# A change to a kernel

A Trainium2 kernel in raw Bass. Each change is traced through the code before it is run; then its result is given, and at the end why.

## The inputs

From the reference program:

~~~python
D_MODEL = 1024
BATCH = 1
SEQ = 256
DEPTH = 1
A_HEADS = 8
A_HEAD_DIM = 64
A_WIDTH = A_HEADS * A_HEAD_DIM
DILATED_PATTERNS = ((128, 1), (512, 4), (2048, 16))
BAND_BLOCK = 128
B_HEADS = 4
QK_NOPE_DIM = 128
QK_ROPE_DIM = 64
QK_HEAD_DIM = QK_NOPE_DIM + QK_ROPE_DIM
V_HEAD_DIM = 128
Q_LORA_RANK = 256
KV_LORA_RANK = 256
B_WIDTH = B_HEADS * V_HEAD_DIM
ROPE_THETA = 10000.0
Q_BLOCK = 128
MIX_WIDTH = A_WIDTH + B_WIDTH
IN_PROJ_WIDTH = 3 * A_WIDTH + Q_LORA_RANK + KV_LORA_RANK + QK_ROPE_DIM
NUM_BUCKETS = 32
MAX_DISTANCE = 2048
N_EXPERTS = 32
TOP_K = 4
D_FF = D_MODEL
SWIGLU_LIMIT = 7.0
SWIGLU_ALPHA = 1.702
EXPERT_BLOCK = 256
RMS_EPS = 1e-6
kernel_name = 'hybrid_dilated_mla_moe_block'
_drawn_inputs = setup_inputs
def setup_inputs(seed: int = 0) -> dict:
    key = jax.random.key(seed)
    ks = jax.random.split(key, 20)
    f32 = jnp.float32
    def nrm(k, shape, scale):
        return jax.random.normal(k, shape, f32) * scale
    def gain(k, shape):
        return 1.0 + 0.02 * jax.random.normal(k, shape, f32)
    L = DEPTH
    return {
        'x': nrm(ks[0], (BATCH, SEQ, D_MODEL), 1.0),
        'attn_norm_g': gain(ks[1], (L, D_MODEL)),
        'w_in': nrm(ks[2], (L, D_MODEL, IN_PROJ_WIDTH), D_MODEL ** -0.5),
        'a_q_norm_g': gain(ks[3], (L, A_HEAD_DIM)),
        'a_k_norm_g': gain(ks[4], (L, A_HEAD_DIM)),
        'rel_bias': nrm(ks[5], (NUM_BUCKETS, A_HEADS), 0.5),
        'q_a_norm_g': gain(ks[6], (L, Q_LORA_RANK)),
        'w_q_b': nrm(ks[7], (L, Q_LORA_RANK, B_HEADS * QK_HEAD_DIM), Q_LORA_RANK ** -0.5),
        'kv_a_norm_g': gain(ks[8], (L, KV_LORA_RANK)),
        'w_kv_b': nrm(ks[9], (L, KV_LORA_RANK, B_HEADS * (QK_NOPE_DIM + V_HEAD_DIM)), KV_LORA_RANK ** -0.5),
        'b_q_norm_g': gain(ks[10], (L, QK_HEAD_DIM)),
        'b_k_norm_g': gain(ks[11], (L, QK_HEAD_DIM)),
        'w_out': nrm(ks[12], (L, MIX_WIDTH, D_MODEL), MIX_WIDTH ** -0.5),
        'ffn_norm_g': gain(ks[13], (L, D_MODEL)),
        'router_w': nrm(ks[14], (L, D_MODEL, N_EXPERTS), D_MODEL ** -0.5),
        'router_b': nrm(ks[15], (L, N_EXPERTS), 0.01),
        'w_gate_up': nrm(ks[16], (L, N_EXPERTS, D_MODEL, 2 * D_FF), D_MODEL ** -0.5),
        'b_gate_up': nrm(ks[17], (L, N_EXPERTS, 2 * D_FF), 0.02),
        'w_down': nrm(ks[18], (L, N_EXPERTS, D_FF, D_MODEL), D_FF ** -0.5),
        'b_down': nrm(ks[19], (L, N_EXPERTS, D_MODEL), 0.02),
    }
def setup_inputs(seed=0):
    import zlib
    import numpy as np
    out = dict(_drawn_inputs(seed))
    spreads = {}
    factors = {'attn_norm_g': 3.108,
     'a_q_norm_g': 2.935,
     'a_k_norm_g': 6.662,
     'q_a_norm_g': 4.427,
     'b_q_norm_g': 3.984,
     'b_k_norm_g': 4.424,
     'b_gate_up': 5.194,
     'b_down': 21.341,
     'kv_a_norm_g': 3.209,
     'ffn_norm_g': 2.863,
     'router_b': 10.185}
    for name, (base, spread) in spreads.items():
        noise = np.random.default_rng([zlib.crc32(name.encode()), seed]).standard_normal(out[name].shape)
        drawn = base * np.exp(spread * noise) if base else spread * noise
        out[name] = jnp.asarray(drawn.astype(out[name].dtype))
    for name, factor in factors.items():
        out[name] = (out[name] * factor).astype(out[name].dtype)
    return out
~~~

## The kernel

This version passes the check below. Parts that the changes do not touch are left out, as marked.

~~~python
from contextlib import ExitStack
import numpy as np
import concourse.bass as bass
from concourse import mybir
F32 = mybir.dt.float32
BF16 = mybir.dt.bfloat16
I32 = mybir.dt.int32
ALU = mybir.AluOpType
ACT = mybir.ActivationFunctionType
AX = mybir.AxisListType.X
P = 128
SEQ, D = 256, 1024
TT = SEQ // P
KD = D // P
HALF = 512
# ... lines 16 to 22 left out
EXPERTS, TOP_K, FF = 32, 4, 1024
LIMIT, ALPHA = 7.0, 1.702
EPS = 1e-6
BUCKETS, MAX_DIST = 32, 2048
NEG = -1e30
LOW = -3e38
SLOT = 64
# ... lines 30 to 33 left out
NCHUNK, DCHUNK = 4, 2
def constants():
    eye = np.eye(P, dtype=np.float32)
    iota = np.tile(np.arange(1, 65, dtype=np.float32), (P, 1))
    before = np.triu(np.ones((P, P), np.float32), 1)
# ... lines 39 to 42 left out
    ang = np.arange(SEQ, dtype=np.float32)[:, None] * inv[None, :]
    cos, sin = np.cos(ang).astype(np.float32), np.sin(ang).astype(np.float32)
    cc = np.concatenate([cos, cos], 1).reshape(TT, P, ROPE).transpose(1, 0, 2).reshape(P, TT * ROPE)
    ss = np.concatenate([-sin, sin], 1).reshape(TT, P, ROPE).transpose(1, 0, 2).reshape(P, TT * ROPE)
    row = np.arange(P, dtype=np.float32)[:, None]
    slot_expert = np.tile(np.arange(EXPERTS, dtype=np.float32), (P, 1))
    eye3 = np.tile(np.eye(EXPERTS, dtype=np.float32), (4, 1))
    c_all = np.concatenate([eye, iota, eye3, causal, cc, ss, np.zeros((P, 128), np.float32), before, ones, row, slot_expert], 1)
    d = 255 - np.arange(384)
    df = np.maximum(d, 1).astype(np.float32)
    half = BUCKETS // 2
    log_b = half + (np.log(df / half) / np.float32(np.log(MAX_DIST / half)) * half).astype(np.int32)
    bucket = np.where(d < half, np.maximum(d, 0), np.minimum(log_b, BUCKETS - 1))
# ... lines 56 to 58 left out
    c_rel = np.concatenate([onehot, np.tile(lnc, (BUCKETS, 1))], 1)
    return np.ascontiguousarray(c_all, np.float32), np.ascontiguousarray(c_rel, np.float32)
C_SMALL = P + 64 + EXPERTS
C_ALL_W = C_SMALL + 2 * P + TT * ROPE * 2 + 128 + 2 * P + 1 + EXPERTS
class Steps:
    def __init__(self, sem, names):
        self.sem, self.names, self.next = sem, list(names), 0
        assert len(set(self.names)) == len(self.names)
    def at(self, name):
        return self.names.index(name) + 1
    def done(self, name, instruction):
# ... lines 70 to 75 stand in the diff
    with ExitStack() as ctx:
        def sb(name, shape, dt=F32):
            return ctx.enter_context(nc.sbuf_tensor(name, shape, dt))
        def sem(name):
            return ctx.enter_context(nc.semaphore(name))
        ring = sb("ring", [P, 2 * KD * 2 * FF])
# ... lines 82 to 87 stand in the diff
        work = sb("work", [P, 4352])
        ident = sb("ident", [P, P])[:, :]
        iota = sb("iota", [P, 64])[:, :]
        eye3 = sb("eye3", [P, EXPERTS])[:, :]
        b_gu = sb("b_gu", [P, HALF])[:, :]
# ... lines 93 to 97 left out
        onehot = sb("onehot", [P, 2, SLOT])
# ... lines 99 to 108 left out
        GT, y_flat, xe_flat, sel_flat, selG_flat, hT, gu_flat = (wcut(n) for n in (256, 1024, 1024, 256, 256, 512, 1024))
        assert w0 == 4352
        y_sb = y_flat.rearrange("p (h n) -> p h n", h=2)
        xeT = xe_flat.rearrange("p (k j) -> p k j", k=KD)
        sel = sel_flat.rearrange("p (t j) -> p t j", t=TT)
        selG = selG_flat.rearrange("p (t j) -> p t j", t=TT)
        g_sb, u_sb = gu_flat[:, 0:512], gu_flat[:, 512:1024]
        sqw = work[:, 0:1280]
        zeros = y_flat[:, 0:HALF]
# ... lines 118 to 121 left out
        hT_last = xe_flat[:, 0:512]
        w_router = hT[:, 0:256].rearrange("p (k e) -> p k e", k=KD)
        k_rot = hT[:, 256:384].rearrange("p (t r) -> p t r", t=TT)
        gq_rope, gk_rope = hT[:, 384:448], hT[:, 448:512]
# ... lines 126 to 128 left out
        before, ones = gu_flat[:, 640:768], gu_flat[:, 768:896]
# ... lines 130 to 132 left out
        def chunks_of(g, chunks=NCHUNK, groups=GROUPS):
# ... lines 134 to 170 left out
        mixT = [late[:, 6144 + t * D:6144 + (t + 1) * D].rearrange("p (k t) -> p k t", k=KD) for t in range(TT)]
        h2T = [flat.rearrange("p (k t) -> p k t", k=KD) for flat in (xe_flat, y_flat)]
# ... lines 173 to 203 left out
        rel_pos = [rcut(TT) for _ in range(2)]
        slot_gate = [rcut(TT) for _ in range(2)]
# ... lines 206 to 213 left out
        tdist = R[0:EXPERTS, 400:400 + MORE]
        tlow = R[0:EXPERTS, 440:440 + MORE]
        table = R[:, 480:480 + 3 * MORE]
        pairs = R[:, 560:561]
# ... lines 218 to 223 stand in the diff
        jobs += [(n, "act", n) for n in ("pC0", "pE0", "pK0")]
        jobs += [(f"xT1{g}", "dve", f"xT1{g}") for g in range(2)] + [(n, "act", n) for n in ("pC1", "pE1", "pK1")]
        jobs += [("gB", "dve", "gB"), ("cT0", "dve", "cT0")]
# ... lines 227 to 238 left out
        place_of = {(t, h): (n, j) for n, (t, hs) in heads_of.items() for j, h in enumerate(hs)}
        jobs += [(n, "dve", f"s{t}h{hs[-1]}") for n, (t, hs) in heads_of.items()]
# ... lines 241 to 247 left out
        ps_gate, ps_up, ps_a, ps_b = (bank[(len(jobs) + n) % 8] for n in range(4, 8))
        jobs += [(n, "dve", n if n[:4] != "rank" else f"posr{n[4]}") for n in tail]
        tail_done = ("oP00", "oP10", "hT00", "oP01", "hT10", "hT01", "oP11a", "lg0", "oP11b", "rank0", "oP11", "hT11", "lg1", "rank1")
        job_at = {n: i for i, (n, _, _) in enumerate(jobs)}
        def bank_of(name):
            return bank[bank_at[job_at[name]]]
        gate_of, up_of, down_of = (ps_gate, ps_a), (ps_up, ps_b), (ps_up, ps_a)
        y_acc = [[bank_of(f"oP{t}{h}") for h in range(2)] for t in range(TT)]
        pe_steps, dve_steps, act_steps, pool_steps = sem("pe_steps"), sem("dve_steps"), sem("act_steps"), sem("pool_steps")
        def first_home(k):
            ps, k0 = (ps_gate, 0) if k < 2 else (ps_a, 2) if k < 6 else (ps_b, 6)
            return ps, (k - k0) * PAIR
        PE = Steps(pe_steps, list(first_done) + [n for n, _, _ in jobs[:-len(tail)] if n not in first_done] + list(tail_done) + ["cnt", "cum", "gateT", "table"])
# ... lines 261 to 289 left out
        POOL = Steps(pool_steps,
                     ["half", "px0", "px1"]
# ... lines 292 to 294 left out
        ld = {n: sem("ld_" + n) for n in ("x0", "x0b", "x1", "g_attn", "gains", "ident", "const", "wCK0", "wCK1", "wCK2", "wCK3", "wCK4", "wCK6", "wQ", "wV", "lora", "rel", "small", "wout0", "wout1",
                                          "bias_a", "b_gu", "b_dn", "gain_pk")}
        st_rev, st_bias = sem("st_rev"), sem("st_bias")
# ... lines 298 to 304 stand in the diff
        xet_first_done, xet_first_ready = sem("xet_first_done"), sem("xet_first_ready")
        gu_first, gu_half = sem("gu_first"), sem("gu_half")
        gt_done, gt_ready = sem("gt_done"), sem("gt_ready")
        gate_ready, up_ready, upgate_ready = sem("gate_ready"), sem("up_ready"), sem("upgate_ready")
# ... lines 309 to 316 stand in the diff
            return t[:, c * (KD // NCHUNK):(c + n) * (KD // NCHUNK), :]
        def gu_dram(e, c, n=1):
# ... lines 319 to 326 stand in the diff
            return DN[b][:, c * (KD // DCHUNK):(c + 1) * (KD // DCHUNK), :]
        SLABS = ((0, 1), (1, 1), (2, 1), (3, 1), (4, 2), (6, 2))
        block = ctx.enter_context(nc.Block())
        @block.sync
        def _(sp):
            w_rows = w_in[0].rearrange("(k p) n -> p k n", p=P)
            w_out_rows = w_out[0].rearrange("(k p) n -> p k n", p=P)
            sp.dma_start(xs[:, 0, 0:HALF], x[0, 0:P, 0:HALF]).then_inc(ld["x0"], 16)
            sp.dma_start(xs[:, 0, HALF:D], x[0, 0:P, HALF:D]).then_inc(ld["x0b"], 16)
            for k, n in SLABS:
                sp.dma_start(w_ce[:, k:k + n], w_rows[:, k:k + n, C_COL:IN_W]).then_inc(ld[f"wCK{k}"], 16)
                sp.dma_start(w_k[:, k:k + n], w_rows[:, k:k + n, 512:1024]).then_inc(ld[f"wCK{k}"], 16)
                if k == 4:
                    sp.dma_start(xs[:, 1, :], x[0, P:SEQ, :]).then_inc(ld["x1"], 16)
            sp.dma_start(iota, c_all[:, P:P + 64]).then_inc(ld["const"], 16)
            sp.dma_start(eye3, c_all[:, P + 64:C_SMALL]).then_inc(ld["const"], 16)
            sp.dma_start(gu_flat[:, 0:C_ALL_W - C_SMALL], c_all[:, C_SMALL:]).then_inc(ld["const"], 16)
# ... lines 344 to 347 left out
            for j in range(4):
                sp.dma_start(b_raw[j * EXPERTS:(j + 1) * EXPERTS, :], b_gate_up[0][:, j * HALF:(j + 1) * HALF]).then_inc(ld["b_gu"], 16)
            sp.dma_start(w_out_sb[0], w_out_rows[:, :, 0:HALF]).then_inc(ld["wout0"], 16)
            sp.dma_start(w_out_sb[1], w_out_rows[:, :, HALF:D]).then_inc(ld["wout1"], 16)
            for g, done in ((3, "pE1"), (0, "pK1"), (1, "pQ1")):
                sp.wait_ge(pe_steps, PE.at(done))
                for c in chunks_of(g):
                    sp.dma_start(fill(GU[0], c), gu_dram(0, c)).then_inc(gu_loaded[0][c], 16)
            for g in range(GROUPS):
                if g == 0:
                    sp.wait_ge(dve_steps, DVE.at("max12"))
                if g == 2:
                    sp.wait_ge(pe_steps, PE.at("pV1"))
                    for c in chunks_of(2):
                        sp.dma_start(fill(GU[0], c), gu_dram(0, c)).then_inc(gu_loaded[0][c], 16)
                    sp.wait_ge(pe_steps, PE.at("vB1"))
                for c in chunks_of(g):
                    sp.dma_start(fill(GU[1], c), gu_dram(1, c)).then_inc(gu_loaded[1][c], 16)
            def first_down(b, c, k0, n):
                sp.dma_start(dn_fill(b, c)[:, k0:k0 + n, :], dn_dram(b, c)[:, k0:k0 + n, :]).then_inc(dn_loaded[b], 16)
# ... lines 368 to 386 left out
            def expert(slot):
                if isinstance(slot, int):
                    return slot
                return sp.value_load(slot_e[0:1, bass.ds(slot, 1)], min_val=0, max_val=EXPERTS - 1)
            def fetch_first():
                e = [expert(b + 2) for b in range(2)]
                for c in range(NCHUNK):
                    sp.wait_ge(gu_first, c + 1)
                    sp.dma_start(fill(GU[0], c)[:, 0:1, :], gu_dram(e[0], c)[:, 0:1, :]).then_inc(gu_half, 16)
                    sp.wait_ge(gu_used, c + 1)
                    sp.dma_start(fill(GU[0], c)[:, 1:2, :], gu_dram(e[0], c)[:, 1:2, :]).then_inc(gu_loaded[0][c - c % 2], 16)
                for c in range(NCHUNK):
                    sp.wait_ge(gu_used, NCHUNK + c + 1)
                    sp.dma_start(fill(GU[1], c), gu_dram(e[1], c)).then_inc(gu_loaded[1][c - c % 2], 16)
                for n in range(2 * DCHUNK):
                    b, c = n // DCHUNK, n % DCHUNK
                    sp.wait_ge(dn_used, n + 1)
                    sp.dma_start(dn_fill(b, c), dn_dram(e[b], c)).then_inc(dn_loaded[b], 16)
            def fetch(i, fine):
                e = [expert(i * 2 + (b + 2)) for b in range(2)]
                m = 1 if fine else 2
                for b in range(2):
                    for c in range(0, NCHUNK, m):
                        sp.wait_ge(gu_used, i * (2 * NCHUNK) + (b * NCHUNK + c + m))
                        sp.dma_start(fill(GU[b], c, m), gu_dram(e[b], c, m)).then_inc(gu_loaded[b][c - c % 2], 16)
                for b in range(2):
                    if fine:
                        for c in range(DCHUNK):
                            sp.wait_ge(dn_used, i * (2 * DCHUNK) + (b * DCHUNK + c + 1))
                            sp.dma_start(dn_fill(b, c), dn_dram(e[b], c)).then_inc(dn_loaded[b], 16)
                    else:
                        sp.wait_ge(dn_used, i * (2 * DCHUNK) + (b + 1) * DCHUNK)
# ... lines 419 to 433 stand in the diff
            sp.wait_ge(dve_steps, DVE.at("main_e"))
            with sp.Fori(1, FINE) as i:
                fetch(i, True)
# ... lines 437 to 448 stand in the diff
                n = job_at[name]
                last_here = [m for m in range(n) if bank_at[m] == bank_at[n]][-1:]
                for m in last_here:
                    _, engine, step = jobs[m]
# ... lines 453 to 460 left out
            keep_busy(HALF)
            keep_busy(3 * P)
            pe.wait_ge(ld["ident"], 16)
            pe.wait_ge(ld["g_attn"], 16)
            b = begin("gA")
            PE.done("gA", nc.tensor.transpose(b[:, 0:8], gr_a, ident[0:8, 0:8]))
            def turn_in(t):
                pe.wait_ge(ld[f"x{t}"], 16)
                for g in range(2):
# ... lines 470 to 472 left out
                    for j in range(4):
                        last = nc.tensor.transpose(b[:, j * P:(j + 1) * P], xs[:, t, (4 * g + j) * P:(4 * g + j + 1) * P], ident)
# ... lines 475 to 480 left out
            def latent(t):
                pe.wait_ge(dve_steps, DVE.at(f"cT{t}"))
                for name, k0, w, n0, n in (("qba", 0, wqb, 0, 384), ("qbb", 0, wqb, 384, 384), ("kva", 2, wkvb, 0, 512), ("kvb", 2, wkvb, 512, 512)):
                    b = begin(f"{name}{t}")
                    for k in range(2):
                        last = nc.tensor.matmul(b[:, 0:n], cT[:, k0 + k, t * P:(t + 1) * P], w[:, k, n0:n0 + n], start=k == 0, stop=k == 1)
                    PE.done(f"{name}{t}", last)
            def slab(t, k0, n, banks):
                pe.wait_ge(ld[f"wCK{k0}"], 32)
                for k in range(k0, k0 + n):
                    if k % 4 == 0:
                        pe.wait_ge(dve_steps, DVE.at(f"xT{t}{k // 4}"))
                    for name, w in ((f"pC{t}", w_ce[:, k, 0:CE_HALF]), (f"pE{t}", w_ce[:, k, CE_HALF:CE_W]), (f"pK{t}", w_k[:, k, :])):
                        last = nc.tensor.matmul(banks[name][:, 0:w.shape[-1]], xT[:, k, t * P:(t + 1) * P], w, start=k == 0, stop=k == KD - 1)
# ... lines 495 to 575 left out
            for g in range(3):
                pe.wait_ge(pool_steps, POOL.at(f"n0{g}"))
# ... lines 578 to 589 left out
            for g in range(6):
                if g < 2:
                    pe.wait_ge(pool_steps, POOL.at(f"n1{g}"))
                else:
                    pe.wait_ge(dve_steps, DVE.at(f"n1{g}"))
                turn(f"P1{g}", [prob[1][:, 2 * g + j // 2, (j % 2) * P:(j % 2 + 1) * P] for j in range(4)])
            def turned(h, kt):
# ... lines 597 to 630 left out
            def logits(t, ks, b):
                for k in ks:
                    if k % 4 == 0:
                        pe.wait_ge(dve_steps, DVE.at(f"hT{t}{k // 4}"))
# ... lines 635 to 662 left out
            def gather_first(blocks, t):
                for k in blocks:
                    ps, at = first_home(k)
                    last = nc.tensor.matmul(ps[:, at:at + PAIR], hn[:, t, k * P:(k + 1) * P], sel[:, t, :], start=False, stop=t == TT - 1,
                                            skip_group_check=True)
# ... lines 668 to 679 left out
            nc.tensor.matmul(ps_gate[:, 2 * PAIR:4 * PAIR], ident, hn[:, 0, 0:SEQ], start=False, stop=True, skip_group_check=True)
# ... lines 681 to 684 left out
            def scatter():
                for t in range(TT):
                    for h in range(2):
                        nc.tensor.matmul(y_acc[t][h][:, :], GT[:, t * P:(t + 1) * P], y_sb[:, h, :],
                                         start=False, stop=False, skip_group_check=True)
            def add_bias(b):
                for u, ps in enumerate((gate_of[b], up_of[b])):
                    for h in range(2):
                        rows = slice((2 * u + h) * EXPERTS, (2 * u + h + 1) * EXPERTS)
                        nc.tensor.matmul(ps[64 * h:64 * h + 64, :], onehot[rows, b, :], b_gu[rows, :], start=False, stop=False,
                                         tile_position=(rows.start, 64 * h))
            def half_columns(w, h):
                return w.rearrange("p (q h c) -> p q h c", h=2, c=4)[:, :, h, :]
            def gate_up_rows(b, rows):
                for k in rows:
                    for u, ps in enumerate((gate_of[b], up_of[b])):
                        for h in range(2):
                            last = nc.tensor.matmul(ps[64 * h:64 * h + 64, :], xeT[:, k, b * SLOT:(b + 1) * SLOT],
                                                    half_columns(GU[b][:, k, u * FF:(u + 1) * FF], h),
                                                    start=k == 0, stop=k == KD - 1)
                return last
            def gate_up_piece(b, c):
                gate_up_rows(b, range(c * KD // NCHUNK, (c + 1) * KD // NCHUNK)).then_inc(gu_used, 1)
            def gate_up(i, b, pieces, fine=False):
                for c in pieces:
                    if c % 2 == 0:
                        pe.wait_ge(gu_loaded[b][c], i * 32 + 16 if fine else (i + 4) * 16)
                    pe.wait_ge(xet_ready, i * 2 + (1 if c < NCHUNK // 2 else 2))
                    gate_up_piece(b, c)
            def gate_up_first(b, pieces):
                for c in pieces:
                    pe.wait_ge(gu_loaded[b][c], 16)
                    pe.wait_ge(xet_ready, 1 if c < NCHUNK // 2 else 2)
                    if b == 0:
                        gate_up_rows(0, range(2 * c, 2 * c + 1)).then_inc(gu_first, 1)
                        gate_up_rows(0, range(2 * c + 1, 2 * c + 2)).then_inc(gu_used, 1)
                    else:
# ... lines 722 to 728 stand in the diff
                pe.wait_ge(h_ready, n + 1)
                for c in range(4):
                    last = nc.tensor.transpose(ps_gate[:, c * P:(c + 1) * P], g_sb[:, c * P:(c + 1) * P], ident)
                last.then_inc(t_done, 1)
            def place_rows(i):
                pe.wait_ge(sel_ready, i * 2 + 1)
                pe.wait_ge(up_ready, i * 2 + 2)
                for t in range(TT):
                    last = nc.tensor.transpose(ps_b[:, t * P:(t + 1) * P], selG[:, t, :], ident)
                last.then_inc(gt_done, 1)
            def down(b):
                for c in range(DCHUNK):
# ... lines 741 to 747 stand in the diff
                pe.wait_ge(hT_ready, i * 2 + 1)
                pe.wait_ge(dn_loaded[0], dn_count)
                down(0)
                turn_hidden(i * 2 + 1)
                pe.wait_ge(gt_ready, i + 1)
                pe.wait_ge(sel_ready, i * 2 + 2)
                gather(range(0, 4)).then_inc(xet_done, 1)
                gather(range(4, KD)).then_inc(xet_done, 1)
                pe.wait_ge(hT_ready, i * 2 + 2)
# ... lines 757 to 759 left out
                down(1)
            def first_pair():
# ... lines 762 to 766 left out
                gate_up_rows(0, range(1, 2)).then_inc(gu_used, 1)
# ... lines 768 to 777 left out
                for t in range(TT):
                    last = nc.tensor.transpose(gate_ps[:, t * P:(t + 1) * P], gate[:, t, :], ident)
# ... lines 780 to 788 left out
                turn_hidden(0)
# ... lines 790 to 792 left out
                place_rows(0)
                down_both(0, 64)
            def pair_of_experts(i, fine):
                gate_up(i, 0, range(0, 2), fine)
                pe.wait_ge(onehot_ready, i * 2 + 1)
                add_bias(0)
                gate_up(i, 0, range(2, 4), fine)
                pe.wait_ge(y_ready, i * 2 + 1)
                gate_up(i, 1, range(0, 2), fine)
                pe.wait_ge(onehot_ready, i * 2 + 2)
                add_bias(1)
                turn_hidden(i * 2)
                gate_up(i, 1, range(2, 4), fine)
                scatter()
                place_rows(i)
                down_both(i, i * 32 + 64 if fine else (i + 7) * 16)
            cnt_ps, cum_ps, table_ps = ps_b[0:EXPERTS, 0:1], ps_b[0:EXPERTS, 8:9], ps_b[:, 64:64 + 3 * MORE]
            gate_ps = ps_a[0:EXPERTS, 0:SEQ]
            pe.wait_ge(act_steps, ACTS.at("b_gu"))
            def last_pair(i):
                gate_up_last(i, 0, range(0, 2))
                pe.wait_ge(onehot_ready, i * 2 + 1)
                add_bias(0)
# ... lines 816 to 846 stand in the diff
            turns_less = pe.value_load(turns[0:1, 0:1], min_val=EXPERTS // 2 - 1, max_val=(EXPERTS + MAX_MORE) // 2 - 1)
            with pe.Fori(1, FINE + 1) as i:
                pair_of_experts(i, True)
# ... lines 850 to 864 stand in the diff
                act.wait_ge(act_steps, ACTS.at(name))
            act.dma_start(ident, c_all[:, 0:P]).then_inc(ld["ident"], 16)
            act.dma_start(gr_a, attn_norm_g[0].rearrange("(k p) -> k p", p=P)).then_inc(ld["g_attn"], 16)
            def square_x(t):
# ... lines 869 to 871 left out
                ACTS.done(f"sqx{t}", nc.scalar.activation(sq[:, 0:D], xs[:, t, :], ACT.Square, scale=float(D) ** -0.5, accum_out=r_x[:, t:t + 1]))
                own(f"sqx{t}")
            square_x(0)
            act.dma_start(rel_tab, c_rel[:, :]).then_inc(ld["rel"], 16)
# ... lines 876 to 889 left out
            def scaled(name, o, n, r):
                act.wait_ge(pe_steps, PE.at(name))
                ACTS.done(name, nc.scalar.activation(o, bank_of(name)[:, 0:n], ACT.Copy, scale=r))
# ... lines 893 to 911 left out
            act.dma_start(bias_a, bass.AP(dram_bias, P - 1, [[A_HEADS * 384 - 1, P], [384, A_HEADS], [1, SEQ]])).then_inc(ld["bias_a"], 16)
# ... lines 913 to 934 left out
            def copied(name, o, i):
# ... lines 936 to 940 left out
            for t in range(TT):
                cols = slice(t * P, (t + 1) * P)
# ... lines 943 to 962 left out
            for u in range(2):
                for h in range(2):
                    for part in range(2):
                        rows = slice((2 * u + h) * EXPERTS, (2 * u + h + 1) * EXPERTS)
# ... lines 967 to 971 left out
            def square(t, g):
                act.wait_ge(dve_steps, DVE.at(f"oP{t}{g}"))
                half = slice(g * HALF, (g + 1) * HALF)
                ACTS.done(f"sq2_{t}{g}", nc.scalar.activation(hn[:, t, half], xs[:, t, half], ACT.Square, scale=float(D) ** -0.5,
                                                              accum_out=ss_2[:, t, g:g + 1]))
            def normalise(t):
                own(f"sq2_{t}1")
                act.wait_ge(pool_steps, POOL.at(f"p2{t}"))
                ACTS.done(f"hn{t}", nc.scalar.activation(hn[:, t, :].rearrange("p (k q) -> p k q", k=KD), xs[:, t, :].rearrange("p (q k) -> p k q", k=KD),
                                                         ACT.Copy, scale=r_2[:, t:t + 1]))
# ... lines 982 to 996 left out
            nc.scalar.activation(GT[0:EXPERTS, :], ps_a[0:EXPERTS, 0:SEQ], ACT.Copy).then_inc(y_ready, 1)
# ... lines 998 to 1000 left out
            def turned_hidden(n, o):
                act.wait_ge(t_done, n + 1)
                nc.scalar.activation(o, ps_gate[:, :], ACT.Copy).then_inc(hT_ready, 1)
            def rows_placed(i):
                act.wait_ge(gt_done, i + 1)
                nc.scalar.activation(GT, ps_b[:, 0:SEQ], ACT.Copy).then_inc(gt_ready, 1)
            def expert_rows(b, n):
                act.wait_ge(dn_used, (n + 1) * DCHUNK)
                for h in range(2):
                    last = nc.scalar.activation(y_sb[64 * b:64 * b + 64, h, :], down_of[b][64 * h:64 * h + 64, :], ACT.Copy)
                last.then_inc(y_ready, 1)
            def pair_of_experts(i):
                sigmoid(0, i * 2)
                turned_hidden(i * 2, hT)
                sigmoid(1, i * 2 + 1)
                rows_placed(i)
                expert_rows(0, i * 2)
                turned_hidden(i * 2 + 1, hT)
# ... lines 1019 to 1037 stand in the diff
            with act.Fori(1, turns_less) as i:
                pair_of_experts(i)
            last_pair(turns_less)
        @block.vector
        def _(dve):
# ... lines 1043 to 1045 left out
            def ps(name, rows=P):
                dve.wait_ge(pe_steps, PE.at(name))
                return bank_of(name)[0:rows, :]
            def mean(name, r, add, times):
                DVE.done(name, V.tensor_scalar(r, r, add, times, ALU.add, ALU.mult))
            def with_gain(name, o, at, n=4):
                src = ps(name)[:, 0:512].rearrange("p (k t) -> p k t", k=4)
# ... lines 1053 to 1055 left out
            DVE.done("gA", V.tensor_copy(gains[:, 0:8], ps("gA")[:, 0:8]))
# ... lines 1057 to 1070 left out
            DVE.done("rel", V.tensor_tensor(rel_rev, ps("rel", A_HEADS)[:, 0:384], rel_tab[0:A_HEADS, 384:768], ALU.add))
# ... lines 1072 to 1074 left out
            DVE.done("gB", V.tensor_copy(gains[:, 8:24], ps("gB")[:, 0:16]))
# ... lines 1076 to 1107 left out
            for t in range(TT):
                cols = slice(t * P, (t + 1) * P)
# ... lines 1110 to 1179 left out
            def place(t):
# ... lines 1181 to 1216 left out
            def first_tokens(k0, n, done):
                ps, o = first_home(k0)
# ... lines 1219 to 1256 left out
            for t in range(TT):
                for b in range(2):
                    last = V.tensor_scalar(selG[:, t, b * SLOT:(b + 1) * SLOT], iota, pos[:, t, b:b + 1], gate[:, t, b:b + 1],
                                           ALU.is_equal, ALU.mult)
            last.then_inc(sel_ready, 1)
            dve.wait_ge(pe_steps, PE.at("table"))
            DVE.done("table", V.tensor_copy(table, ps_b[:, 64:64 + 3 * MORE]))
# ... lines 1264 to 1270 left out
            DVE.done("first_m", V.tensor_scalar(slot_first[:, EXPERTS:SLOTS], table[:, 0:MORE], -8.0 * SLOT, 8.0 * SLOT, ALU.mult, ALU.add))
            own("first_m")
            DVE.done("first", V.scalar_tensor_tensor(slot_first[:, EXPERTS:SLOTS], table[:, MORE:2 * MORE], float(SLOT), slot_first[:, EXPERTS:SLOTS], ALU.mult, ALU.add))
            def select():
                for t in range(TT):
                    for b in range(2):
                        last = V.tensor_scalar(sel[:, t, b * SLOT:(b + 1) * SLOT], iota, rel_pos[b][:, t:t + 1], None, ALU.is_equal)
                last.then_inc(sel_ready, 1)
                for t in range(TT):
                    for b in range(2):
                        last = V.tensor_scalar(selG[:, t, b * SLOT:(b + 1) * SLOT], iota, rel_pos[b][:, t:t + 1], slot_gate[b][:, t:t + 1],
                                               ALU.is_equal, ALU.mult)
                last.then_inc(sel_ready, 1)
            def hidden(b, n):
                dve.wait_ge(gu_used, (n + 1) * NCHUNK)
# ... lines 1286 to 1294 left out
            def pair_of_experts(i):
# ... lines 1296 to 1298 left out
                dve.wait_ge(gt_done, i + 1)
# ... lines 1300 to 1303 left out
            pair_of_experts(0)
            turns_less = dve.value_load(turns[0:1, 0:1], min_val=EXPERTS // 2 - 1, max_val=(EXPERTS + MAX_MORE) // 2 - 1)
            with dve.Fori(1, turns_less) as i:
# ... lines 1307 to 1321 stand in the diff
            def own(name):
                pool.wait_ge(pool_steps, POOL.at(name))
            def rotate(kind, t, o, scratch, cos, sin):
# ... lines 1325 to 1332 left out
            POOL.done("half", G.memset(minus_half[:, :], -0.5))
            own("half")
# ... lines 1335 to 1359 left out
            for b in range(2):
                G.tensor_copy(onehot[:, b, :], eye3[:, b:b + 1].to_broadcast([P, SLOT])).then_inc(onehot_ready, 1)
# ... lines 1362 to 1364 left out
            for g in range(3):
                weighted(f"n0{g}", prob[0][:, 4 * g:4 * g + 4, :], den[:, 0, 4 * g:4 * g + 4], [P, 4, P], "rden0")
            for g in range(2):
                weighted(f"n1{g}", prob[1][:, 2 * g:2 * g + 2, :], den[:, 1, 2 * g:2 * g + 2], [P, 2, SEQ], "rden10")
            pool.wait_ge(pe_steps, PE.at("vB1"))
            POOL.done("zero_G", G.memset(GT, 0.0))
# ... lines 1371 to 1374 left out
            def slot_expert(n):
                if isinstance(n, int):
                    return n
                return pool.value_load(slot_e[0:1, bass.ds(n, 1)], min_val=0, max_val=EXPERTS - 1)
            def select(b, n):
                e = slot_expert(n)
                first = slot_first[:, bass.ds(n, 1)]
                G.tensor_tensor(rel_pos[b].unsqueeze(2), pos[:, :, bass.ds(e, 1)], first.unsqueeze(1).to_broadcast([P, TT, 1]),
                                ALU.subtract).then_inc(select_steps, 1)
                G.tensor_copy(slot_gate[b].unsqueeze(2), gate[:, :, bass.ds(e, 1)]).then_inc(select_steps, 1)
            def pair_of_experts(i):
                for b in range(2):
                    select(b, i * 2 + (b + 2))
                for b in range(2):
                    e = slot_expert(i * 2 + (b + 2))
                    pool.wait_ge(gu_used, i * (2 * NCHUNK) + (b + 1) * NCHUNK)
                    G.tensor_copy(onehot[:, b, :], eye3[:, bass.ds(e, 1)].to_broadcast([P, SLOT])).then_inc(onehot_ready, 1)
# ... lines 1392 to 1394 left out
            with pool.Fori(1, turns_less) as i:
                pool.wait_ge(sel_ready, i * 2 + 1)
                pair_of_experts(i)
_INS = ['x', 'attn_norm_g', 'w_in', 'a_q_norm_g', 'a_k_norm_g', 'rel_bias', 'q_a_norm_g', 'w_q_b', 'kv_a_norm_g', 'w_kv_b',
        'b_q_norm_g', 'b_k_norm_g', 'w_out', 'ffn_norm_g', 'router_w', 'router_b', 'w_gate_up', 'b_gate_up', 'w_down', 'b_down']
def kernel(**inputs):
    import numpy as _np
    import concourse.bacc as _bacc
    from concourse import mybir as _mybir
    from concourse.bass_utils import run_bass_kernel_spmd as _run
# ... lines 1405 to 1417 stand in the diff
    return r.results[0]["out_0_dram"]
~~~

## The check

Each version is built for the chip and then run in the instruction-level simulator with its race detector on. The run must end, and the outputs must be finite and agree with the reference within bounds. A version can fail by a data race, a semaphore race, a deadlock, NaN or inf, wrong values, a read of memory that it has not written, or a refusal by the build. The simulator fills memory that was never written with NaN and refuses most reads of bytes that still belong to an earlier tile.

## Change 1, to the kernel above

~~~diff
--- before.py
+++ after.py
@@ -70,6 +70,8 @@
         assert self.names[self.next] == name, (self.names[self.next], name)
         self.next += 1
         instruction.then_inc(self.sem, 1)
+def by_column_quarters(w):
+    return w.reshape(EXPERTS, P, DCHUNK, KD // DCHUNK, 4, D // 4).transpose(0, 1, 2, 4, 3, 5).reshape(EXPERTS, P, KD * D)
 def layer_kernel(nc, x, attn_norm_g, w_in, a_q_norm_g, a_k_norm_g, rel_bias, q_a_norm_g, w_q_b, kv_a_norm_g,
                  w_kv_b, b_q_norm_g, b_k_norm_g, w_out, ffn_norm_g, router_w, router_b, w_gate_up, b_gate_up,
                  w_down, b_down, c_all, c_rel, out):
@@ -82,6 +84,8 @@
         dring = sb("dring", [P, 2 * KD * D])
         GU = [ring[:, b * KD * 2 * FF:(b + 1) * KD * 2 * FF].rearrange("p (k n) -> p k n", k=KD) for b in range(2)]
         DN = [dring[:, b * KD * D:(b + 1) * KD * D].rearrange("p (k n) -> p k n", k=KD) for b in range(2)]
+        DN_FLAT = [dring[:, b * KD * D:(b + 1) * KD * D] for b in range(2)]
+        down_w = [flat.rearrange("p (c q k n) -> p c q k n", c=DCHUNK, q=4, k=KD // DCHUNK) for flat in DN_FLAT]
         late = dring[:, KD * D:]
         xs = late[:, 4096:6144].rearrange("p (t n) -> p t n", t=TT)
         hn = sb("hn", [P, TT, D])
@@ -218,6 +222,10 @@
         PAIR = 2 * SLOT
         FINE = 3
         y_out = ring[:, 0:2 * D].rearrange("p (t n) -> p t n", t=TT)
+        GT_end = ring[:, 2 * D:2 * D + 4 * P].rearrange("p (b t n) -> p b t n", b=2, t=TT)
+        y_first = ring[:, 2 * D + 512:2 * D + 1024]
+        y_half = ring[:, 2 * D + 1024:2 * D + 1280]
+        y_quarter = [ring[:, 2 * D + 1280 + q * P:2 * D + 1408 + q * P] for q in range(2)]
         bank = [ctx.enter_context(nc.psum_tensor(f"bank{i}", [P, HALF], F32)) for i in range(8)]
         jobs = [("gA", "dve", "gA")]
         jobs += [(f"xT0{g}", "dve", f"xT0{g}") for g in range(2)] + [("rel", "dve", "rel")]
@@ -298,7 +306,8 @@
         st_out = sem("st_out")
         gu_loaded = [[sem(f"gu_loaded{b}{c}") for c in range(NCHUNK)] for b in range(2)]
         dn_loaded = [sem(f"dn_loaded{b}") for b in range(2)]
-        gu_last = [[sem(f"gu_last{b}{c}") for c in range(NCHUNK)] for b in range(2)]
+        GU_LAST = ((0, 0, 2), (0, 2, 2), (1, 0, 2), (1, 2, 1), (1, 3, 1))
+        gu_last = {(b, c): sem(f"gu_last{b}{c}") for b, c, _ in GU_LAST}
         gu_used, dn_used = sem("gu_used"), sem("dn_used")
         select_steps, sel_ready, onehot_ready = sem("select_steps"), sem("sel_ready"), sem("onehot_ready")
         xet_done, xet_ready = sem("xet_done"), sem("xet_ready")
@@ -309,8 +318,9 @@
         sig_ready, h_ready = sem("sig_ready"), sem("h_ready")
         t_done, hT_ready = sem("t_done"), sem("hT_ready")
         y_ready, y_final, out_ready = sem("y_ready"), sem("y_final"), sem("out_ready")
-        dn_last, y_last0, y_last1, out_dve = sem("dn_last"), sem("y_last0"), sem("y_last1"), sem("out_dve")
-        LAST_DOWN = tuple((0, r, 2) for r in range(0, KD, 2)) + ((1, 0, 2), (1, 2, 2)) + tuple((1, r, 1) for r in range(4, KD))
+        dn_last, y_end, out_dve = sem("dn_last"), sem("y_end"), sem("out_dve")
+        EIGHTH = KD * D // 8
+        LAST_DOWN = ((0, 0, 4), (0, 4, 4), (1, 0, 2), (1, 4, 2), (1, 2, 1), (1, 6, 1), (1, 3, 1), (1, 7, 0.5), (1, 7.5, 0.5))
         dn_last_loaded = [sem(f"dn_last_loaded{n}") for n in range(len(LAST_DOWN))]
         SEL_OPS = 4
         def fill(t, c, n=1):
@@ -319,8 +329,8 @@
             w = w_gate_up[e] if isinstance(e, int) else w_gate_up[bass.ds(e, 1)].rearrange("a d f -> (a d) f")
             return w.rearrange("(p k) f -> p k f", k=KD)[:, c * (KD // NCHUNK):(c + n) * (KD // NCHUNK), :]
         def dn_whole(e):
-            w = w_down[e] if isinstance(e, int) else w_down[bass.ds(e, 1)].rearrange("a d f -> (a d) f")
-            return w.rearrange("(p k) f -> p k f", p=P)
+            w = w_down[e] if isinstance(e, int) else w_down[bass.ds(e, 1)].rearrange("a p f -> (a p) f")
+            return w.rearrange("p (k n) -> p k n", k=KD)
         def dn_dram(e, c):
             return dn_whole(e)[:, c * (KD // DCHUNK):(c + 1) * (KD // DCHUNK), :]
         def dn_fill(b, c):
@@ -419,15 +429,21 @@
                         sp.dma_start(DN[b], dn_whole(e[b])).then_inc(dn_loaded[b], 16)
             def fetch_last(i):
                 e = [expert(i * 2 + (b + 2)) for b in range(2)]
-                for b in range(2):
-                    for c in range(NCHUNK):
-                        sp.wait_ge(gu_used, i * (2 * NCHUNK) + (b * NCHUNK + c + 1))
-                        sp.dma_start(fill(GU[b], c), gu_dram(e[b], c)).then_inc(gu_last[b][c], 16)
-                for n, (b, r, rows) in enumerate(LAST_DOWN):
-                    c, k = r // 4, r % 4
-                    if k == 0:
-                        sp.wait_ge(dn_used, i * (2 * DCHUNK) + b * DCHUNK + c + 1)
-                    sp.dma_start(dn_fill(b, c)[:, k:k + rows, :], dn_dram(e[b], c)[:, k:k + rows, :]).then_inc(dn_last_loaded[n], 16)
+                def gate_up(b):
+                    for _, c, m in GU_LAST[:2] if b == 0 else GU_LAST[2:]:
+                        sp.wait_ge(gu_used, i * (2 * NCHUNK) + (b * NCHUNK + c + m))
+                        sp.dma_start(fill(GU[b], c, m), gu_dram(e[b], c, m)).then_inc(gu_last[b, c], 16)
+                def down(n):
+                    b, at, size = LAST_DOWN[n]
+                    sp.wait_ge(dn_used, i * (2 * DCHUNK) + (b * DCHUNK + (2 if at >= 4 else 1)))
+                    flat = slice(int(at * EIGHTH), int((at + size) * EIGHTH))
+                    source = w_down[bass.ds(e[b], 1)].rearrange("a p f -> (a p) f")
+                    sp.dma_start(DN_FLAT[b][:, flat], source[:, flat]).then_inc(dn_last_loaded[n], 16)
+                gate_up(0)
+                down(0)
+                gate_up(1)
+                for n in range(1, len(LAST_DOWN)):
+                    down(n)
             fetch_first()
             sp.wait_ge(dve_steps, DVE.at("turns_less"))
             turns_fetch = sp.value_load(turns[0:1, 1:2], min_val=EXPERTS // 2 - 2, max_val=(EXPERTS + MAX_MORE) // 2 - 2)
@@ -437,12 +453,12 @@
             with sp.Fori(FINE, turns_fetch) as i:
                 fetch(i, False)
             fetch_last(turns_fetch)
-            for h in range(2):
-                for t in range(TT):
-                    sp.wait_ge(out_dve if h == 0 else out_ready, t + 1)
-                    half = slice(h * HALF, (h + 1) * HALF)
-                    sp.dma_start(out[0, t * P:(t + 1) * P, half], y_out[:, t, half]).then_inc(st_out, 16)
-            sp.wait_ge(st_out, 16 * 2 * TT)
+            for n, (t, n0, n1) in enumerate(((0, 0, 512), (1, 0, 512), (0, 512, 768), (1, 512, 768))):
+                sp.wait_ge(out_ready, n + 1)
+                sp.dma_start(out[0, t * P:(t + 1) * P, n0:n1], y_out[:, t, n0:n1]).then_inc(st_out, 16)
+            sp.wait_ge(out_dve, 1)
+            sp.dma_start(out[0, P:SEQ, 768:D], y_out[:, 1, 768:D]).then_inc(st_out, 16)
+            sp.wait_ge(st_out, 16 * 6)
         @block.tensor
         def _(pe):
             def begin(name):
@@ -722,7 +738,8 @@
                         gate_up_piece(1, c)
             def gate_up_last(i, b, pieces):
                 for c in pieces:
-                    pe.wait_ge(gu_last[b][c], 16)
+                    if (b, c) in gu_last:
+                        pe.wait_ge(gu_last[b, c], 16)
                     pe.wait_ge(xet_ready, i * 2 + (1 if c < NCHUNK // 2 else 2))
                     gate_up_piece(b, c)
             def turn_hidden(n):
@@ -741,7 +758,7 @@
                     for k in range(4):
                         o = k * P + c * SLOT
                         for h in range(2):
-                            last = nc.tensor.matmul(down_of[b][64 * h:64 * h + 64, :], hT[:, o:o + SLOT], DN[b][:, c * 4 + k, h * HALF:(h + 1) * HALF],
+                            last = nc.tensor.matmul(down_of[b][64 * h:64 * h + 64, :], hT[:, o:o + SLOT], down_w[b][:, c, 2 * h:2 * h + 2, k, :],
                                                     start=c == 0 and k == 0, stop=c == DCHUNK - 1 and k == 3)
                     last.then_inc(dn_used, 1)
             def down_both(i, dn_count):
@@ -816,31 +833,79 @@
                 gate_up_last(i, 0, range(2, 4))
                 pe.wait_ge(y_ready, i * 2 + 1)
                 scatter()
+                place_last(i)
+                turn_hidden(i * 2)
+                pe.wait_ge(hT_ready, i * 2 + 1)
+                pe.wait_ge(dn_last_loaded[0], 16)
+                down_first(0)
+                pe.wait_ge(gt_ready, i + 1)
                 gate_up_last(i, 1, range(0, 2))
                 pe.wait_ge(onehot_ready, i * 2 + 2)
                 add_bias(1)
-                turn_hidden(i * 2)
                 gate_up_last(i, 1, range(2, 4))
-                pe.wait_ge(hT_ready, i * 2 + 1)
-                down_last(0, range(0, 6), ps_up, hT)
+                pe.wait_ge(dn_last_loaded[1], 16)
+                down_first(1).then_inc(dn_last, 1)
                 turn_hidden(i * 2 + 1)
-                place_rows(i)
-                down_last(0, range(6, 8), ps_up, hT)
-                pe.wait_ge(gt_ready, i + 1)
+                pe.wait_ge(y_end, 1)
+                for t in range(TT):
+                    for h in range(2):
+                        place = slice(64 * h, 64 * h + 64)
+                        nc.tensor.matmul(y_acc[t][h][:, :], GT_end[place, 0, t, :], y_first[place, :], start=False, stop=False, skip_group_check=True)
                 pe.wait_ge(hT_ready, i * 2 + 2)
-                down_last(1, range(0, 8), ps_b, hT_last)
-            def down_last(b, rows, ps, h_sb):
-                for r in rows:
-                    c, k = r // 4, r % 4
-                    for n, (piece_b, piece_r, _) in enumerate(LAST_DOWN):
-                        if (piece_b, piece_r) == (b, r):
-                            pe.wait_ge(dn_last_loaded[n], 16)
-                    o = k * P + c * SLOT
+                for c in range(DCHUNK):
+                    pe.wait_ge(dn_last_loaded[2 + c], 16)
+                    last = down_half(c)
+                last.then_inc(dn_last, 1)
+                pe.wait_ge(dn_last_loaded[4], 16)
+                down_quarter(ps_b, 2, 0, range(0, 4))
+                pe.wait_ge(y_end, 2)
+                add_rows(0, 0, 256, y_half)
+                pe.wait_ge(dn_last_loaded[5], 16)
+                down_quarter(ps_b, 2, 1, range(0, 4)).then_inc(dn_last, 1)
+                pe.wait_ge(dn_last_loaded[6], 16)
+                down_quarter(ps_a, 3, 0, range(0, 4))
+                pe.wait_ge(y_end, 3)
+                add_rows(1, 0, 128, y_quarter[0])
+                for n in range(2):
+                    pe.wait_ge(dn_last_loaded[7 + n], 16)
+                    last = down_quarter(ps_a, 3, 1, range(2 * n, 2 * n + 2))
+                last.then_inc(dn_last, 1)
+                pe.wait_ge(y_end, 4)
+                add_rows(1, 256, 128, y_quarter[1])
+            def hidden_rows(h_sb, c, k):
+                return h_sb[:, k * P + c * SLOT:k * P + (c + 1) * SLOT]
+            def down_first(c):
+                for k in range(4):
                     for h in range(2):
-                        last = nc.tensor.matmul(ps[64 * h:64 * h + 64, :], h_sb[:, o:o + SLOT], DN[b][:, r, h * HALF:(h + 1) * HALF],
-                                                start=r == 0, stop=r == KD - 1)
-                if rows[-1] == KD - 1:
-                    last.then_inc(dn_last, 1)
+                        last = nc.tensor.matmul(ps_up[64 * h:64 * h + 64, :], hidden_rows(hT, c, k), down_w[0][:, c, 2 * h:2 * h + 2, k, :],
+                                                start=c == 0 and k == 0, stop=c == 1 and k == 3)
+                return last
+            def down_half(c):
+                for k in range(4):
+                    for g in range(2):
+                        last = nc.tensor.matmul(ps_a[64 * g:64 * g + 64, 0:256], hidden_rows(hT_last, c, k), down_w[1][:, c, g, k, :],
+                                                start=c == 0 and k == 0, stop=c == 1 and k == 3)
+                return last
+            def down_quarter(ps, q, c, rows):
+                for k in rows:
+                    for g in range(2):
+                        last = nc.tensor.matmul(ps[64 * g:64 * g + 64, 0:P], hidden_rows(hT_last, c, k), down_w[1][:, c, q, k, g * P:(g + 1) * P],
+                                                start=c == 0 and k == 0, stop=c == 1 and k == 3)
+                return last
+            def place_last(i):
+                pe.wait_ge(sel_ready, i * 2 + 1)
+                for b in range(2):
+                    for t in range(TT):
+                        for g in range(2):
+                            o = (b * TT + t) * P
+                            last = nc.tensor.matmul(ps_b[64 * g:64 * g + 64, o:o + P], selG[:, t, b * SLOT:(b + 1) * SLOT], ident, start=True, stop=True)
+                last.then_inc(gt_done, 1)
+            def add_rows(h, n0, n, y):
+                for g, t in ((0, 0), (1, 1), (0, 1), (1, 0)):
+                    place = slice(64 * g, 64 * g + 64)
+                    last = nc.tensor.matmul(y_acc[t][h][:, n0 + g * n:n0 + (g + 1) * n], GT_end[place, 1, t, :], y[place, :],
+                                            start=False, stop=True, skip_group_check=True)
+                last.then_inc(y_final, 1)
             first_pair()
             pe.wait_ge(gu_half, 16 * NCHUNK)
             pe.wait_ge(dve_steps, DVE.at("turns_less"))
@@ -850,15 +915,6 @@
             with pe.Fori(FINE + 1, turns_less) as i:
                 pair_of_experts(i, False)
             last_pair(turns_less)
-            for h, copied in ((0, y_last0), (1, y_last1)):
-                for q in range(2):
-                    pe.wait_ge(copied, 2 + q)
-                    cols = slice(q * 256, (q + 1) * 256)
-                    for t in range(TT):
-                        last = nc.tensor.matmul(y_acc[t][h][:, cols], GT[:, t * P:(t + 1) * P], y_sb[:, h, cols],
-                                                start=False, stop=True, skip_group_check=True)
-                        if q == 1:
-                            last.then_inc(y_final, 1)
         @block.scalar
         def _(act):
             def own(name):
@@ -1019,19 +1075,21 @@
                 expert_rows(1, i * 2 + 1)
             def last_pair(i):
                 sigmoid(0, i * 2)
+                act.wait_ge(gt_done, i + 1)
+                nc.scalar.activation(GT_end, ps_b[:, :].rearrange("p (b t n) -> p b t n", b=2, t=TT), ACT.Copy).then_inc(gt_ready, 1)
                 turned_hidden(i * 2, hT)
                 sigmoid(1, i * 2 + 1)
+                act.wait_ge(dn_last, 1)
+                nc.scalar.activation(y_first, ps_up[:, :], ACT.Copy).then_inc(y_end, 1)
                 turned_hidden(i * 2 + 1, hT_last)
-                rows_placed(i)
-                act.wait_ge(dn_last, 1)
-                nc.scalar.activation(y_sb[0:64, 0, :], ps_up[0:64, :], ACT.Copy).then_inc(y_last0, 1)
-                act.wait_ge(dn_last, 2)
-                for q in range(2):
-                    cols = slice(q * 256, (q + 1) * 256)
-                    nc.scalar.activation(y_sb[64:128, 0, cols], ps_b[0:64, cols], ACT.Copy).then_inc(y_last0, 1)
-                for t in range(TT):
-                    act.wait_ge(y_final, TT + t + 1)
-                    nc.scalar.activation(y_out[:, t, HALF:D], y_acc[t][1][:, :], ACT.Copy).then_inc(out_ready, 1)
+                for n, (h, n0, n1) in enumerate(((0, 0, 512), (1, 0, 256))):
+                    act.wait_ge(y_final, n + 1)
+                    for t in range(TT):
+                        nc.scalar.activation(y_out[:, t, h * HALF + n0:h * HALF + n1], y_acc[t][h][:, n0:n1], ACT.Copy).then_inc(out_ready, 1)
+                act.wait_ge(y_final, 3)
+                nc.scalar.activation(y_out[:, 0, 768:D], y_acc[0][1][:, 256:HALF], ACT.Copy).then_inc(out_ready, 1)
+                act.wait_ge(out_ready, 5)
+                act.dma_start(out[0, 0:P, 768:D], y_out[:, 0, 768:D]).then_inc(st_out, 16)
             pair_of_experts(0)
             act.wait_ge(dve_steps, DVE.at("turns_less"))
             turns_less = act.value_load(turns[0:1, 0:1], min_val=EXPERTS // 2 - 1, max_val=(EXPERTS + MAX_MORE) // 2 - 1)
@@ -1307,15 +1365,11 @@
                 pair_of_experts(i)
             for b in range(2):
                 hidden(b, turns_less * 2 + b)
-            dve.wait_ge(dn_last, 1)
-            V.tensor_copy(y_sb[0:64, 1, :], ps_up[64:128, :]).then_inc(y_last1, 1)
-            dve.wait_ge(dn_last, 2)
-            for q in range(2):
-                cols = slice(q * 256, (q + 1) * 256)
-                V.tensor_copy(y_sb[64:128, 1, cols], ps_b[64:128, cols]).then_inc(y_last1, 1)
-            for t in range(TT):
-                dve.wait_ge(y_final, t + 1)
-                V.tensor_copy(y_out[:, t, 0:HALF], y_acc[t][0][:, :]).then_inc(out_dve, 1)
+            for n, (y, ps) in enumerate(((y_half, ps_a), (y_quarter[0], ps_b), (y_quarter[1], ps_a))):
+                dve.wait_ge(dn_last, 2 + n)
+                V.tensor_copy(y, ps[:, 0:y.shape[-1]]).then_inc(y_end, 1)
+            dve.wait_ge(y_final, 3)
+            V.tensor_copy(y_out[:, 1, 768:D], y_acc[1][1][:, 256:HALF]).then_inc(out_dve, 1)
         @block.gpsimd
         def _(pool):
             G = nc.gpsimd
@@ -1405,13 +1459,15 @@
     nc = _bacc.Bacc("TRN2", target_bir_lowering=False, num_devices=1, dynamic_dma_scratch_size=1024)
     c_all, c_rel = constants()
     arrays, args = {}, []
-    for name, a in [(n, inputs[n]) for n in _INS] + [("c_all", c_all), ("c_rel", c_rel)]:
+    laid = {n: inputs[n] for n in _INS}
+    laid["w_down"] = by_column_quarters(_np.asarray(inputs["w_down"])[0])
+    for name, a in [*laid.items(), ("c_all", c_all), ("c_rel", c_rel)]:
         a = _np.ascontiguousarray(a)
         arrays[f"in_{name}_dram"] = a
         args.append(nc.dram_tensor(f"in_{name}_dram", a.shape, _mybir.dt.from_np(a.dtype), kind="ExternalInput").ap())
     args.append(nc.dram_tensor("out_0_dram", (1, SEQ, D), _mybir.dt.float32, kind="ExternalOutput").ap())
     for i, name in enumerate(_INS):
-        if name in ("w_gate_up", "w_down"):
+        if name == "w_gate_up":
             args[i] = args[i][0]
     layer_kernel(nc, *args)
     r = _run(nc, [arrays], core_ids=[0])
~~~

### Trace

1. Hunks in order.
- `by_column_quarters`: host relayout of `w_down` to `(p, c, q, k, n)`, shape [32, 128, 8192].
- `DN_FLAT`, `down_w`: views of `dring`.
- `GT_end`, `y_first`, `y_half`, `y_quarter`: new views of `ring`.
- `gu_last` becomes five semaphores.
- `y_end` replaces `y_last0/1`; `LAST_DOWN` is counted in eighths, nine semaphores.
- `dn_whole` reads the new layout.
- `fetch_last`: new pieces, waits on `gu_used`, `dn_used`.
- SP stores: five, `st_out` to 96.
- `gate_up_last`: conditional wait.
- `down`: moving operand `down_w`.
- PE `last_pair` rewritten; banks `ps_up`, `ps_a`, `ps_b`, `ps_gate`, `y_acc`.
- Old PE tail removed.
- ACT `last_pair`: new copies, one store.
- DVE tail: three copies, one output copy.
- `kernel`: `w_down` passed relaid.

2. Layout. The old `(p k) f` view gives row p·8+r, r = 4c+k; the reshape has the same split. Flat offset is c·4096 + q·1024 + k·256 + n. `dn_fill(b, c)` and `dn_dram(e, c)` both cover flat c·4096..(c+1)·4096, so every copy keeps the layout. `down_w[b][:, c, 2h:2h+2, k, :]` gives columns 512h..512h+512 in order. Lines 368 to 386, which call `first_down`, are left out; its two sides are sliced alike.

3. Ring views. `y_out` 0..2048, `GT_end` 2048..2560, `y_first` 2560..3072, `y_half` 3072..3328, `y_quarter` 3328..3456 and 3456..3584. They are disjoint. All lie in `GU[0]` rows 0 and 1 (4096 elements), chunk 0. Is chunk 0 still read when `GT_end` is written? ACT writes after `gt_done`, raised in `place_last`, which follows `gate_up_last(i, 0, ...)` on PE. The Trainium skill, "TensorE: Matmul & The Clock Gate", states that matmuls complete in program order. The fill `gu_last[0, 0]` was waited for before those reads. Closed.

4. Fetch waits, with j = `turns_fetch` = i−1. Gate-up waits are 8j+2, 8j+4, 8j+6, 8j+7, 8j+8, each matching the last chunk overwritten. PE waits on (0,0), (0,2), (1,0), (1,2), (1,3); c=1 is covered by the two-chunk pieces, and so is (0,3). Down piece 0 waits 4j+1 (chunk 0 of `DN[0]`), piece 1 waits 4j+2, b=1 pieces wait 4j+3 for `at` < 4 and 4j+4 otherwise. Does `down(0)` before `gate_up(1)` block anything? `dn_used` 4j+1 comes from pair j's `down(0)`, which needs nothing from `fetch_last`. No cycle.

5. Pieces against readers. Piece 2 (eighths 0–1) is c=0, q=0,1; piece 3 (4–5) is c=1, q=0,1: `down_half(c)`. Piece 4 is c0 q2, piece 5 c1 q2, piece 6 c0 q3, piece 7 flat 7168..7680 = c1 q3 k 0–1, piece 8 k 2–3. Each matches its wait.

6. Columns. `y_half`: group g holds columns 256g.., added at `y_acc[t][0]` g·256. `y_quarter[0]`: 512+128g, at `y_acc[t][1]` g·128. `y_quarter[1]`: 768+128g, at 256+128g. `place_last` writes `selG` slots transposed into both partition halves; index `(b·TT+t)·P` agrees with the `GT_end` view. Each is a single `start=True, stop=True` matmul, and clearing bits leaves data. Values are consistent.

7. `place_last` drops `pe.wait_ge(up_ready, i*2+2)` and writes `ps_b` early. Who last read `ps_b`? ACT's `rows_placed(i−1)` and the copy of the gather, made known by `gt_ready` i and `xet_ready` 2i+2, both waited earlier; the gather's body is left out. `ps_a` last held `down(1)` of pair i−1, read by `expert_rows(1)`, covered by `y_ready` 2i+1. `gate_up_last(i, 1)` overwrites `ps_b` only after `gt_ready, i+1`. `ps_up` is rewritten by `down_first(0)` after `h_ready` 2i+1 and `hT_ready` 2i+1.

8. Is `selG` for pair i ready at `sel_ready` 2i+1? Counts: the first `selG` gives 1; each `select()` adds `sel`, then `selG`: pair 1 gets 2 and 3. So 2i+1 is pair i's `selG`, and the DVE writes it after `gt_done` i. Ordered.

9. `GT` against `scatter`. The last pair no longer writes `GT`; `scatter()` reads pair i−1's `GT`. No hazard.

10. Deadlock walk. ACT: sigmoid 0, `gt_done` i+1, `t_done` 2i+1, sigmoid 1, `dn_last` 1, `t_done` 2i+2. PE raises these in the same order; `down_first(1)` precedes `turn_hidden(2i+1)`, and `y_end` 1 follows `dn_last` 1. `hT_last` is `xe_flat`, whose last readers, the gate-up matmuls, precede `t_done` 2i+2. Transposes into `ps_gate` follow `hT_ready` 2i+1.

11. `y_end` has two producers. ACT gives 1; the DVE's first increment needs `dn_last` 2, raised after PE's `wait_ge(y_end, 1)`. Values 2, 3, 4 need `dn_last` 2, 3, 4 in turn; `dn_last` 3 follows the wait for 2, and 4 follows the wait for 3. Unambiguous.

12. Bank reuse. `down_half` writes `ps_a` and `down_quarter(ps_b, 2, 0)` writes `ps_b` after `h_ready` 2i+2. The DVE reads `ps_a` (`y_end` 2) while PE writes `ps_b`. `down_quarter(ps_a, 3, 0)` follows the wait on `y_end` 2. The DVE reads `ps_b` while PE writes `ps_a`. No clash.

13. `y_acc[t][1]` banks. `add_rows(1, 0, 128, ...)` raises `y_final` 2. ACT then reads `y_acc[t][1][:, 0:256]` for t=0,1, all 128 partitions, raising `out_ready` 3 and 4. PE goes on: pieces 7, 8, `dn_last` 4, `wait_ge(y_end, 4)`, then `add_rows(1, 256, 128, ...)` writes columns 256..512 of the same two banks, all partitions. Does anything put ACT's reads before these writes? `y_end` 4 comes from the DVE, which waits only on `dn_last`. PE never waits on `out_ready`. The columns are disjoint, but the Trainium skill, "PSUM — Partial Sum Buffer", states that two engines on one bank and quadrant collide even at different columns. The pair is unordered.

14. The same banks after `y_final` 3: the DVE reads `y_acc[1][1][:, 256:HALF]` with no wait on `out_ready` 4, while ACT's read of `y_acc[1][1][:, 0:256]` is unordered with it. That is a second same-bank pair.

15. Row tiles. In `add_rows`, entries (0,0) and (1,0) write bank `y_acc[0][h]` from row tiles 0 and 64; the order (0,0), (1,1), (0,1), (1,0) puts (1,1) and (0,1) back to back on bank `y_acc[1][h]` from different row tiles, with no wait. The same page lists different row tiles writing one bank as a collision. This happens first in `add_rows(0, 0, 256, y_half)`. The `y_first` matmuls use four different banks; bank `y_acc[t][1]` then receives row tile 0 writes only after waits on PE.

16. Stores. `out_ready` 1–4 match SP's four slices; ACT waits for 5 before its own store; `out_dve` 1 covers the last. Six stores, 96.

17. Weighing. Layout, semaphore counts and operands hold, and no cycle appears. Steps 13 to 15 show unordered accesses to one PSUM bank: the row-tile pair comes first, and the ACT read against the PE write in step 13 has no ordering on any schedule. The forecast is a PSUM bank conflict.

Verdict before the run: it fails with a data race (chance of passing: 30 in 100).

### Result

The version failed with a data race.

~~~text
PsumBankConflict: PSUM bank conflict (core 0): PE WRITE(bank0) and the earlier PE WRITE(bank0) both use PSUM bank 0, partitions 0-31, and nothing orders them: the earlier instruction is PE instruction #2508 and engine PE is only synchronized with PE instructions through #2498. PSUM collision: two Tensor Engine matmuls from different row tiles (stationary operands at SBUF partitions 64 and 0, tiling mode 64x128) write the same PSUM bank quadrant (partitions 0-127 and 0-127) without ordering. The PE array runs different row tiles of one tiling mode concurrently; on trn2 this is NRT error 1004 (PSUM_COLLISION) at 4 or more fp32 columns per matmul and silently wrong sums at 1-2 columns.
Prior Instruction I-1793 :  PE Matmult out=[dt.float32@bank0_set+256:[[512, 128], [1, 256]]] in=[dt.float32@ring_set+2100224:[[32768, 64], [1, 256]], dt.float32@ring_set+2099584:[[32768, 64], [1, 128]]] start_tensor_calc=False stop_tensor_calc=True tile_size=(64, 128) tile_position=(64, 0) 
Current Instruction I-1794 :  PE Matmult out=[dt.float32@bank0_set:[[512, 128], [1, 256]]] in=[dt.float32@ring_set+3072:[[32768, 64], [1, 256]], dt.float32@ring_set+2432:[[32768, 64], [1, 128]]] start_tensor_calc=False stop_tensor_calc=True tile_size=(64, 128) tile_position=(0, 0) 
~~~

## Trying a fix

Step 15 finds it: in `add_rows(0, 0, 256, y_half)`, I-1793 (`bank0_set+256`, position (64, 0)) is entry (1,1), I-1794 (position (0, 0)) is (0,1), both on `y_acc[1][0]`. PE #2498 is the last `down_half` matmul. Steps 13 and 14 name further unordered pairs on `y_acc[t][1]`.

~~~diff
--- before.py
+++ after.py
@@ -320,4 +320,5 @@
         y_ready, y_final, out_ready = sem("y_ready"), sem("y_final"), sem("out_ready")
         dn_last, y_end, out_dve = sem("dn_last"), sem("y_end"), sem("out_dve")
+        rows_added = sem("rows_added")
         EIGHTH = KD * D // 8
         LAST_DOWN = ((0, 0, 4), (0, 4, 4), (1, 0, 2), (1, 4, 2), (1, 2, 1), (1, 6, 1), (1, 3, 1), (1, 7, 0.5), (1, 7.5, 0.5))
@@ -872,4 +873,5 @@
                 last.then_inc(dn_last, 1)
                 pe.wait_ge(y_end, 4)
+                pe.wait_ge(out_ready, 4)
                 add_rows(1, 256, 128, y_quarter[1])
             def hidden_rows(h_sb, c, k):
@@ -903,4 +905,7 @@
             def add_rows(h, n0, n, y):
                 for g, t in ((0, 0), (1, 1), (0, 1), (1, 0)):
+                    if (g, t) == (0, 1):
+                        last.then_inc(rows_added, 1)
+                        pe.wait_ge(rows_added, 1 + h + n0 // 256)
                     place = slice(64 * g, 64 * g + 64)
                     last = nc.tensor.matmul(y_acc[t][h][:, n0 + g * n:n0 + (g + 1) * n], GT_end[place, 1, t, :], y[place, :],
~~~

Entry (1,1) completes before the swapped pair starts; counts 1, 2, 3 match the three calls, and between calls `dn_last` and `y_end` already order PE. The wait for `out_ready` 4 puts ACT's reads before PE's last writes and, through `y_final` 3, before the DVE's read. ACT's increments 3 and 4 need only `y_final` 2, so no cycle forms. One semaphore is added where the change removed several. A hidden later fault remains the chief risk. Chance of passing: 87 in 100.

The patched version passed the check.

The run confirms that ordering (1, 1) before (0, 1) cures the row-tile fault; the wait also orders (0, 0) before (1, 0) on `y_acc[0][h]`. The patched version was not run on a chip. No run tested `pe.wait_ge(out_ready, 4)` alone, so it is not proven that the check would object to the pairs of steps 13 and 14. That wait gives up the overlap of ACT's copies with the last additions.

## Why change 1 failed

The rule is in the Trainium skill, "PSUM — Partial Sum Buffer": different row tiles may not write one bank and quadrant at once, and software must order them; disjoint columns do not help. A chip would be harmed: status 1004 at four or more fp32 columns, and these matmuls write 256. Before the change, `scatter` and the old PE tail took all 128 rows of `GT` as one tile. The old `y_final` rose only with a bank's last write.

The trace in hindsight. Step 15 decided it, naming the pair and the call. Its last sentence holds too, read in full: `y_first` writes bank `y_acc[t][1]` from partition 64, and the writes from partition 0 in `add_rows(1, 0, 128, ...)` come only after further waits on PE. Inside that call the unordered pair recurs. Step 7 rested on the left-out gather, and step 2 on the left-out calls of `first_down`.

The failing run stopped before the accesses of steps 13 and 14, so it says nothing of them. The patched version orders both: ACT's reads come before PE's last writes, and the DVE's read waits for `y_final` 3, which those writes raise. It keeps the layout and fetch waits of steps 2 to 6, which therefore hold in the simulator.

To carry over. When a change splits a matmul's contraction into halves at partitions 0 and 64, list the bank and row tile of each matmul in issue order. Two writes to one PSUM bank and quadrant from different row tiles of one tiling mode must be ordered, by a wait that covers the first one's completion or an explicit drain, even on disjoint columns.
